# A change to a kernel

A Trainium2 kernel in Tile. Each change is traced through the code before it is run; then its result is given, and at the end why.

## The inputs

From the reference program:

~~~python
D_MODEL = 1024
BATCH = 1
SEQ = 128
DEPTH = 2
DEC_BATCH = 1
DEC_SEQ = 512
PAST_LEN = 256
GRID_W = 64
N_MIXERS = 2
N_NA_LAYERS = (DEPTH + 1) // 2
N_SSM_LAYERS = DEPTH // 2
NA_HEADS = 16
HEAD_DIM = D_MODEL // NA_HEADS
ATTN_SCALE = HEAD_DIM ** -0.5
WIN_R = 8
WIN_C = 16
Q_BLOCK_C = 16
KEY_BLOCK_C = 2 * WIN_C
ATTN_Q_BLOCK = 128
SSM_GROUP = 16
SSM_GROUPS = D_MODEL // SSM_GROUP
SSM_STATE = 64
N_DIR = 2
D_FF = -(-8 * D_MODEL // (3 * 256)) * 256
N_MOD = 6
EPS = 1e-6
kernel_name = "hybrid_natten_s5_diffusion_step"
~~~

The reference program's inputs, by name, type and shape:

~~~text
x_prompt: float32 [1, 128, 1024]
x_sample: float32 [1, 512, 1024]
cache_k: float32 [1, 1, 256, 16, 64]
cache_v: float32 [1, 1, 256, 16, 64]
state_ssm_re: float32 [1, 1, 2, 64, 64]
state_ssm_im: float32 [1, 1, 2, 64, 64]
c: float32 [1, 1024]
c_ctx: float32 [1024]
norm_mix: float32 [2, 1024]
norm_ffn: float32 [2, 1024]
ada_w: float32 [2, 1024, 6144]
ada_b: float32 [2, 6144]
na_w_qkv: float32 [1, 1024, 3072]
na_w_o: float32 [1, 1024, 1024]
na_q_gain: float32 [1, 64]
na_k_gain: float32 [1, 64]
na_rpb: float32 [1, 16, 15, 31]
ssm_lambda_re: float32 [1, 2, 64, 64]
ssm_lambda_im: float32 [1, 2, 64, 64]
ssm_log_step: float32 [1, 2, 64]
ssm_b_re: float32 [1, 2, 64, 64, 16]
ssm_b_im: float32 [1, 2, 64, 64, 16]
ssm_c_re: float32 [1, 2, 64, 16, 64]
ssm_c_im: float32 [1, 2, 64, 16, 64]
ssm_d: float32 [1, 1024]
ssm_w_glu: float32 [1, 1024, 2048]
ffn_w1: float32 [2, 1024, 2816]
ffn_w3: float32 [2, 1024, 2816]
ffn_w2: float32 [2, 2816, 1024]
~~~

## The kernel

This version passes the check below. Parts that the changes do not touch are left out, as marked.

~~~python
# ... lines 1 to 3 stand in the diff
import concourse.bass as bass
import concourse.tile as tile
from concourse import mybir
from concourse.masks import make_identity
F32 = mybir.dt.float32
F32R = mybir.dt.float32r
BF16 = mybir.dt.bfloat16
F16 = mybir.dt.float16
I32 = mybir.dt.int32
# ... lines 13 to 15 left out
PSUM = bass.MemoryType.PSUM
DRAM = bass.MemoryType.DRAM
P = 128
D = 1024
KT = D // P
NTOK = 640
HALF = 320
NCTX = 128
HEADS = 16
HD = 64
NPAIR = HEADS // 2
# ... lines 27 to 31 left out
GROUPS = 64
GC = 16
TC = 8
GT = P // GC
NST = 64
NCOL = 81
WROW = 82
NPW = 9
LC = 16
# ... lines 41 to 50 left out
BW = 2 * 648 + 16
NP = 96
SH, SC, GA = 0, 1, 2
# ... lines 54 to 56 left out
JOB = 40
def tail_order(n, tail=4):
    r = [(m, h) for m in range(n - tail) for h in range(2)]
    return r + [(m, h) for h in range(2) for m in range(n - tail, n)]
def head_order(n, head=2):
    return [(m, h) for h in range(2) for m in range(head)] + [(m, h) for m in range(head, n) for h in range(2)]
def psplit(ap):
    v = ap.rearrange("p (t j) -> p t j", j=LC + LL)
    return ((0, v[:, :, 0:LC]), (1, v[:, :, LC:]))
class Kernel:
    def __init__(self, tc, a, o, dbg=None, stop=None):
        self.tc, self.nc, self.a, self.o, self.dbg, self.stop = tc, tc.nc, a, o, dbg or {}, stop
    def load_w(self, src, nk):
        nc = self.nc
        raw = self.wraw.tile([P, KT, P], F32, tag="wraw", name="wraw")
        nc.sync.dma_start(raw[:, :nk, :], src)
        pool, tag = self.wsets[self.wi % len(self.wsets)]
        self.wi += 1
        wh = pool.tile([P, KT, P], F32R, tag="wh" + tag, name="wh")
        wl = pool.tile([P, KT, P], F32R, tag="wl" + tag, name="wl")
        nc.scalar.activation(wh[:, :nk, :], raw[:, :nk, :], AF.Copy)
        nc.vector.tensor_tensor(wl[:, :nk, :], raw[:, :nk, :], wh[:, :nk, :], op=ALU.subtract)
        return wh, wl
    def wpool(self, es, name, raw, sets):
        self.wraw = es.enter_context(self.tc.tile_pool(name=name + "r", bufs=raw, side="right", reuse_waits="tile"))
        p = es.enter_context(self.tc.tile_pool(name=name, bufs=1, side="right", reuse_waits="tile"))
        self.wsets = [(p, f"{name}{i}") for i in range(sets)]
        self.wi = 0
    def htiles(self, raw=False):
        tiles = [[self.hp.tile([P, 4 * 648], F32R, tag=tag, name=tag) for _ in range(2)] for tag in ("hh", "hl")]
        parts = [[t[k // 4][:, (k % 4) * 648 : (k % 4) * 648 + NTOK] for k in range(KT)] for t in tiles]
        return (parts, tiles) if raw else parts
    def btiles(self, n):
        parts = []
        for _ in range(2):
# ... lines 92 to 104 stand in the diff
        nc.scalar.activation(r0, ms, AF.Abs_reciprocal_sqrt, bias=self.eps, scale=1.0 / dim)
        t = pool.tile([P, n], F32, tag="rs_b", name="rs_b", bufs=1)
        nc.scalar.activation(t, r0, AF.Square)
        nc.vector.scalar_tensor_tensor(t, ms, dim * EPS, t, op0=ALU.add, op1=ALU.mult)
        nc.vector.tensor_scalar(t, t, -0.5 / dim, 1.5, op0=ALU.mult, op1=ALU.add)
        if mult is None:
            nc.vector.tensor_tensor(r0, t, r0, op=ALU.mult)
        else:
            nc.vector.scalar_tensor_tensor(r0, t, mult, r0, op0=ALU.mult, op1=ALU.mult)
        return r0
    def ada(self, layer, which, fts):
        nc = self.nc
        for ft in fts:
            raw = self.adap.tile([P, D], F32, tag="adaw", name="adaw")
            nc.sync.dma_start(raw, self.a["ada"][layer, which * KT + ft])
            for cond in range(2):
                junk = self.adap.tile([P, D], BF16, tag="adaj", name="adaj", bufs=1)
                nc.vector.scalar_tensor_tensor(
                    junk, raw, 1.0, self.cs[:, cond, :], op0=ALU.mult, op1=ALU.mult,
                    accum_out=self.macc[:, layer, which, ft, cond : cond + 1],
                )
            b = self.adab[:, layer, which, ft : ft + 1]
            dst = self.mod[:, layer, which, ft, :]
            src = self.macc[:, layer, which, ft, :]
            if which in (1, 4):
                gn = self.normg[:, layer, which // 3, ft : ft + 1]
                nc.vector.tensor_scalar(dst, src, b, 1.0, op0=ALU.add, op1=ALU.add)
                nc.vector.tensor_scalar(dst, dst, gn, None, op0=ALU.mult)
            else:
                nc.vector.tensor_scalar(dst, src, b, None, op0=ALU.add)
    def modcol(self, layer, which, ft, cond):
        return self.mod[:, layer, which, ft, cond : cond + 1]
# ... lines 137 to 141 left out
            s = self.npool.tile([P, HALF], F32, tag="xr", name="sq", bufs=4)
# ... lines 143 to 146 left out
        t = self.npool.tile([P, HALF], F32, tag="xr", name="xr", bufs=4)
        nc.vector.tensor_tensor(t, x, rs, op=ALU.mult)
        for c, ti in segs(t):
# ... lines 150 to 154 left out
    def split(self, hi, lo, x):
        self.nc.scalar.activation(hi, x, AF.Copy)
        self.nc.vector.tensor_tensor(lo, x, hi, op=ALU.subtract)
    def norm_ms(self, acc):
        ms = self.aux.tile([P, HALF], F32, tag="aux", name="ms")
        self.nc.tensor.matmul(ms, self.ones, acc, start=True, stop=True)
        return ms
    def norm_split(self, half, ms, xsrc, hh, hl, layer, sub, segs):
        c0 = half * HALF
        rs = self.rstd(self.npool, ms, HALF, float(D))
        for k in range(KT):
            h = self.modulate(xsrc(k, c0), rs, layer, sub, k, segs)
            self.split(hh[k][:, c0 : c0 + HALF], hl[k][:, c0 : c0 + HALF], h)
# ... lines 168 to 170 left out
        for (c, xi), (_, pi) in zip(psplit(xs), psplit(ps)):
# ... lines 172 to 177 left out
    def run(self):
        tc, nc, a = self.tc, self.nc, self.a
        with ExitStack() as es:
            pool = lambda name, bufs=1, **kw: es.enter_context(tc.tile_pool(name=name, bufs=bufs, **kw))
            cp = pool("const")
            self.dp = pool("dp", space=DRAM)
# ... lines 184 to 192 left out
            x0 = self.xp.tile([P, KT, NTOK], F32, tag="x", name="x0")
            self.cs = cp.tile([P, 2, D], F32, name="cs")
            self.adab = cp.tile([P, 2, 6, KT], F32, name="adab")
            nc.sync.dma_start(self.adab, a["ada_b"])
            self.normg = cp.tile([P, 2, 2, KT], F32, name="normg")
            nc.sync.dma_start(self.normg, a["norms"])
            self.macc = cp.tile([P, 2, 6, KT, 2], F32, name="macc")
# ... lines 200 to 217 stand in the diff
                self.ffn(0)
# ... lines 219 to 231 stand in the diff
                self.bg = iter(())
                self.ffn(1)
    def attention_layer(self, x0):
# ... lines 235 to 242 stand in the diff
            self.gain = self.ap.tile([P, P], F32, name="gain", bufs=1)
            self.gcol = self.ap.tile([P, 2], F32, name="gcol", bufs=1)
            self.mhalf = self.ap.tile([P, 8], F32, name="mhalf", bufs=1)
            nc.gpsimd.memset(self.mhalf, -0.5)
            self.h = self.htiles()
            jobs = [("qk", 0), ("v", 0), ("qk", 1)]
            for c in range(1, NPAIR // 2):
                jobs += [("qk", 2 * c), ("v", c), ("qk", 2 * c + 1)]
            self.jobs = iter(jobs)
# ... lines 252 to 272 stand in the diff
                        at += 1
                    if 0 <= i + 1 < n:
                        self.weigh(st[i + 1])
                    while at < to:
                        next(fill, None)
                        at += 1
                    if 0 <= i < n:
                        self.values(st[i], st.get(i - 1))
                    if i >= 0 and i % 10 in (1, 4, 7):
                        w = next(ada, None)
                        if w:
                            with tc.issue_after(self.mark.ins):
                                self.ada(0, w[0], (w[1],))
# ... lines 286 to 293 stand in the diff
        ct = self.ap.tile([P, KT, 2], F32, name="condt", bufs=1)
        nc.sync.dma_start(ct, a["cond_t"])
        cr = self.ap.tile([1, 2 * D], F32, tag="vp", name="condr", bufs=3)
        nc.sync.dma_start(cr, a["cond"])
        for k in range(0, KT, 2):
            nc.sync.dma_start(x0[:, k : k + 2, :], a["x_old"][:, k : k + 2, :])
        nc.sync.dma_start(self.gain, a["kgain"].broadcast_to([P, P]))
# ... lines 301 to 303 left out
        for i in range(4):
            ps = self.psT.tile([P, 512], F32, tag="pt", name="csps")
            nc.tensor.matmul(ps, self.ones[0:1, :], cr[:, i * 512 : (i + 1) * 512], start=True, stop=True)
            nc.scalar.activation(self.cs.rearrange("p c d -> p (c d)")[:, i * 512 : (i + 1) * 512], ps, AF.Silu)
        ms = [self.psS.tile([P, 512], F32, tag="s", name="ms") for _ in range(2)]
        for k in range(KT):
            sq = self.ap.tile([P, 2, NTOK], F32, tag="qkl", name="sq0")[:, 0, :]
            nc.scalar.activation(sq, x0[:, k, :], AF.Square)
            for i in range(2):
                nc.tensor.matmul(ms[i][:, :HALF], self.ones, sq[:, i * HALF : (i + 1) * HALF], start=(k == 0), stop=(k == KT - 1))
        self.ada(0, SC, range(2))
        sh = [self.mm.tile([P, 512], F32, tag="mm", name="shps") for _ in range(2)]
        for k in range(KT):
            raw = self.ap.tile([P, D], F32, tag="vp", name="adas", bufs=3)
            nc.sync.dma_start(raw, a["ada_sh"][k])
            for i in range(2):
                nc.tensor.matmul(sh[i][:2, :], ct[:, k, :], raw[:, i * 512 : (i + 1) * 512], start=(k == 0), stop=(k == KT - 1))
# ... lines 321 to 323 left out
        for i in range(2):
            nc.scalar.activation(row[:, i, :], sh[i][:2, :], AF.Copy)
        for k in range(KT):
            nc.tensor.transpose(tp[:, 2 * k : 2 * k + 2], row[:, k // 4, (k % 4) * P : (k % 4 + 1) * P], self.ident[:2, :2])
        nc.vector.tensor_tensor(
            self.mod[:, 0, SH], tp[:, : 2 * KT].rearrange("p (k c) -> p k c", c=2),
            self.adab[:, 0, SH].unsqueeze(2).broadcast_to([P, KT, 2]), op=ALU.add,
        )
        rs = self.ap.tile([P, 2, NTOK], F32, tag="qkh", name="rs0")
        r, t = rs[:, 0, :], rs[:, 1, :]
        for i in range(2):
            c = slice(i * HALF, (i + 1) * HALF)
            nc.scalar.activation(r[:, c], ms[i][:, :HALF], AF.Abs_reciprocal_sqrt, bias=self.eps, scale=1.0 / D)
            nc.scalar.activation(t[:, c], r[:, c], AF.Square)
            nc.vector.scalar_tensor_tensor(t[:, c], ms[i][:, :HALF], D * EPS, t[:, c], op0=ALU.add, op1=ALU.mult)
            nc.vector.tensor_scalar(t[:, c], t[:, c], -0.5 / D, 1.5, op0=ALU.mult, op1=ALU.add)
            nc.vector.tensor_tensor(r[:, c], t[:, c], r[:, c], op=ALU.mult)
        for k in range(KT):
# ... lines 342 to 349 stand in the diff
            for c, cols in ((0, slice(0, NCTX)), (1, slice(NCTX, NTOK))):
                nc.vector.tensor_scalar(
                    x0[:, k, cols], x0[:, k, cols], self.modcol(0, SC, k, c), self.modcol(0, SH, k, c), op0=ALU.mult, op1=ALU.add
                )
            self.split(h[0][k], h[1][k], x0[:, k, :])
            for t in range(5):
                self.token_matmuls(ps[t][:, :256], t, w, k)
        self.fetch()
        n = [self.qk_norm(ps[t][:, :256], 1) for t in range(2)]
        for t in range(5):
            self.qk_store(n.pop(0), t, 1, 0)
            if t < 3:
                n.append(self.qk_norm(ps[t + 2][:, :256], 1))
    def fetch(self):
        job = next(self.jobs, None)
        if job is None:
            return
        src = self.a["w_qk" if job[0] == "qk" else "w_v"][job[1]]
        w = [self.load_w(src[i], KT) for i in range(2)]
        v = lambda ap: ap.rearrange("p a b -> p (a b)").rearrange("p (k n) -> p k n", n=256)
        self.jw.append((job, [[v(w[i][part]) for i in range(2)] for part in range(2)]))
# ... lines 371 to 376 left out
    def projections(self, n):
        late = []
        for _ in range(n):
            self.fetch()
            (kind, i), w = self.jw.pop(0)
            if kind == "qk":
                self.jqk[i] = [self.ap.tile([P, 2, NTOK], F32R, tag=tag, name=tag) for tag in ("qkh", "qkl")]
            else:
                for pr in range(2):
                    self.jv[2 * i + pr] = self.ap.tile([P, 3, 10, P], BF16, tag="vp", name="vp", bufs=3)
            for t0, n in ((0, 2), (2, 2), (4, 1)):
                ps = self.mm.tile([P, 512], F32, tag="mm", name="qkps")
                for t in range(t0, t0 + n):
                    for k in range(KT):
                        self.token_matmuls(ps[:, (t - t0) * 256 : (t - t0 + 1) * 256], t, w, k)
                        yield
                    if late:
                        self.qk_store(*late.pop())
                if kind == "qk":
                    late.append((self.qk_norm(ps[:, : n * 256], n), t0, n, i))
                else:
                    self.v_split(i, ps[:, : n * 256].rearrange("p (t h d) -> p t h d", h=2, d=P), t0, n)
            if kind == "v":
                for pr in range(2):
                    self.v_rest(2 * i + pr)
        for _ in range(8):
            yield
        self.qk_store(*late.pop())
# ... lines 405 to 416 left out
        nc.vector.tensor_tensor(v(y), v(ps), ss.unsqueeze(2).broadcast_to([P, g, HD]), op=ALU.mult)
        return y
    def qk_store(self, y, t0, n, hp):
# ... lines 420 to 428 left out
        for i in range(2):
            hi, lo = (d[:, i, t0 * P : (t0 + n) * P] for d in self.jqk[hp])
            src, g = tq[:, i * n * P : (i + 1) * n * P], self.gcol[:, i : i + 1]
# ... lines 432 to 437 left out
        nc.vector.tensor_tensor(rr, src, dst(0), op=ALU.subtract)
        nc.scalar.activation(dst(1), rr, AF.Copy)
        nc.vector.tensor_tensor(dst(2), rr, dst(1), op=ALU.subtract)
# ... lines 441 to 456 left out
    def scores(self, hp, b, j):
# ... lines 458 to 501 left out
    def values(self, u, before):
# ... lines 503 to 512 left out
        for t, v in enumerate(vt):
# ... lines 514 to 519 left out
        nc.scalar.activation(u["otok"][:, j * HD : (j + 1) * HD], o, AF.Copy, scale=u["sm"][:, 2:3])
    def turn(self, u, ot):
# ... lines 522 to 524 left out
        if b < 0:
            dst = ot[:, hp, :].rearrange("p (t j) -> p t j", t=TC)[:, :, 0:LC]
            src = pt.rearrange("p (j t) -> p t j", t=TC)
            nc.scalar.activation(dst, src, AF.Copy)
        else:
            for g in range(2):
# ... lines 531 to 570 stand in the diff
            g = self.htiles()
            w = {}
            for f, half in head_order(nf, 2 if ci == 0 else 0):
# ... lines 574 to 599 stand in the diff
                        self.sumsq_add(self.acc[half], x[:, m, c0 : c0 + HALF], m == 0)
                    else:
# ... lines 602 to 610 stand in the diff
        e.tensor_tensor(outr, outr, tmp, op=ALU.subtract)
        e.tensor_tensor(outi, ar, bi, op=ALU.mult)
        e.tensor_tensor(tmp, ai, br, op=ALU.mult)
        e.tensor_tensor(outi, outi, tmp, op=ALU.add)
    def trig_arg(self, out, th, t):
        e = self.nc.vector
        e.tensor_scalar(t, th, INV2PI, MAGIC, op0=ALU.mult, op1=ALU.add)
        e.tensor_scalar(t, t, -MAGIC, None, op0=ALU.add)
        for i, c in enumerate((PI_A, PI_B, PI_C)):
            e.scalar_tensor_tensor(out, t, -c, out if i else th, op0=ALU.mult, op1=ALU.add)
        e.tensor_scalar(out, out, PI32, -PI32, op0=ALU.min, op1=ALU.max)
    def exp(self, out, x, t, r, i):
        e = self.nc.vector
        e.tensor_scalar(x, x, 88.0, -87.0, op0=ALU.min, op1=ALU.max)
        e.tensor_scalar(t, x, 1.0 / math.log(2.0), MAGIC, op0=ALU.mult, op1=ALU.add)
        e.tensor_scalar(t, t, -MAGIC, None, op0=ALU.add)
        for n, c in enumerate((LN2_A, LN2_B)):
            e.scalar_tensor_tensor(r, t, -c, r if n else x, op0=ALU.mult, op1=ALU.add)
        e.tensor_scalar(t, t, 127.0, float(1 << 23), op0=ALU.add, op1=ALU.mult)
# ... lines 630 to 644 left out
        e.tensor_scalar(u, mag, float(TC), None, op0=ALU.mult)
# ... lines 646 to 648 left out
        e.tensor_scalar(th, th, float(TC), None, op0=ALU.mult)
# ... lines 650 to 654 left out
        nc.scalar.activation(are, t, AF.Sin, bias=self.halfpi, scale=-1.0)
        nc.scalar.activation(c8, u, AF.Sin, bias=self.halfpi, scale=-1.0)
# ... lines 657 to 672 left out
    def ssm_prep(self):
        nc, a = self.nc, self.a
        sp, e = self.sp, nc.vector
        G, L = GROUPS, 2 * NST
        are, aim, fre, fim, _, c8, s8 = (self.lt[:, i] for i in range(7))
# ... lines 678 to 681 left out
        for k in range(TC):
            ps = self.aux.tile([P, 512], F32, tag="aux", name="zT")
# ... lines 684 to 720 left out
        for ct in range(KT):
# ... lines 722 to 735 left out
    def rotations(self, g0, c8, s8):
        nc, sp = self.nc, self.sp
# ... lines 738 to 744 left out
        while n < LL:
            tmp = sp.tile([P, GT, 32], F32, tag="etmp", name="etmp")[:, :, :n]
            br, bi = (en[:, i, :, n : n + 1].broadcast_to([P, GT, n]) for i in range(2))
# ... lines 748 to 751 left out
    def store_rotations(self, ct, et):
        nc = self.nc
        g0 = ct * GT
# ... lines 755 to 763 left out
    def input_matrices(self, ct, h, qd):
        nc, a, sp = self.nc, self.a, self.sp
# ... lines 766 to 773 left out
    def chunk_outputs(self, ct, h, pt, fe):
        nc, a, sp, e = self.nc, self.a, self.sp, self.nc.vector
# ... lines 776 to 782 left out
        br, bi = (cb[:, 0, i].unsqueeze(2).broadcast_to(full) for i in range(2))
# ... lines 784 to 798 left out
    def chunk_response(self, ct, h, c, dcol):
        nc, sp, e = self.nc, self.sp, self.nc.vector
# ... lines 801 to 803 left out
        dm = sp.tile([48, n, GC], F32, tag="dm", name="dm")
        e.tensor_tensor(
            dm[32:48], self.ident[32:48, 32:48].unsqueeze(1).broadcast_to([GC, n, GC]),
            dcol[32:48, gs : gs + n].unsqueeze(2).broadcast_to([GC, n, GC]), op=ALU.mult,
        )
        td = self.dp.tile([GC, n, (2 * TC - 1) * GC], F32, tag="td", name="td", bufs=2)
        kk = sp.tile([48, n, NPW * GC], F32, tag="o", name="kk")
        for j in range(0, n, 2):
            ps = self.aux.tile([P, 512], F32, tag="aux", name="kkps")
            for g in range(j, j + 2):
                for i in range(2):
                    nc.tensor.matmul(
                        ps[:48, (g - j) * 144 : (g - j + 1) * 144], bb[:, i, g].rearrange("p k c -> p (k c)"),
                        co[:, i, g].rearrange("p k c -> p (k c)"), start=(i == 0), stop=(i == 1),
                    )
            nc.scalar.activation(kk[:, j : j + 2].rearrange("p g n -> p (g n)"), ps[:48, :288], AF.Copy)
        both = kk[32:48, :, 128:144]
        e.tensor_tensor(both, both, dm[32:48], op=ALU.add)
        nc.sync.dma_start(td[:, :, 0 : 7 * GC], kk[16:32, :, GC : 8 * GC])
        nc.sync.dma_start(td[:, :, 7 * GC : 8 * GC], both)
        nc.sync.dma_start(td[:, :, 8 * GC :], kk[0:16, :, 0 : 7 * GC])
# ... lines 825 to 860 stand in the diff
            s0 = rp.tile([P, 2, GROUPS], F32, name="s0")
            nc.sync.dma_start(s0, a["ssm_s0"])
            fin = rp.tile([P, 2, GROUPS], F32, name="fin")
            dmask = rp.tile([P, WROW], F32, name="dmask")
# ... lines 865 to 879 stand in the diff
                nc.sync.dma_start(bt, self.bd[ct])
                et = mp.tile([P, 2, NX], F32, tag="et", name="et", bufs=2)
                nc.sync.dma_start(et, self.ed[ct].rearrange("p i g c -> p i (g c)"))
                cm = mp.tile([P, 2, 2, GT // 2, P], F32, tag="cm", name="cm")
# ... lines 884 to 907 stand in the diff
                vs = []
                for i in range(2):
                    nc.scalar.activation(w[i][:NST, LC + 1 : NW : WROW], s0[:NST, i, g0 : g0 + GT], AF.Copy)
                    nc.scalar.activation(w[i][NST:, WROW : NW + 1 : WROW], s0[NST:, i, g0 : g0 + GT], AF.Copy)
                    v = mp.tile([P, NW + 1], F32, tag=f"v{i}", name="v")
                    nc.vector.tensor_tensor_scan(v[:NST, 1:], dc[:NST, :NW], w[i][:NST, :NW], 0.0, op0=ALU.mult, op1=ALU.add)
                    nc.vector.tensor_tensor_scan(v[NST:, NW - 1 :: -1], dc[NST:, NW:0:-1], w[i][NST:, NW:0:-1], 0.0, op0=ALU.mult, op1=ALU.add)
                    nc.scalar.activation(fin[:NST, i, g0 : g0 + GT], v[:NST, LC + 1 : NW : WROW], AF.Copy)
# ... lines 916 to 932 stand in the diff
                zv = zg.rearrange("p (b g) t j -> p b g t j", b=2)[:, :, :, ct % 2, :]
                nc.scalar.activation(zv[:, :, :, :LC], yv[:, :, :, :LC], AF.Gelu_apprx_tanh)
                nc.scalar.activation(zv[:, :, :, LC:], yv[:, :, :, LC + 1 : NCOL], AF.Gelu_apprx_tanh)
                if ct % 2:
                    zc = mp.tile([P, TC, 2, LC + LL], F32, tag="zc", name="zc")
                    for t in range(TC):
                        nc.sync.dma_start(zc[:, t].rearrange("p k j -> p (k j)"), zg[t * GC : (t + 1) * GC].rearrange("p g k j -> p g (k j)"))
# ... lines 940 to 972 stand in the diff
def perm_layer0():
    s = np.arange(512).reshape(8, 8, 8).transpose(1, 0, 2).reshape(-1)
    return np.concatenate([np.arange(128), 128 + s])
def perm_layer1():
    p = np.arange(128).reshape(LC, TC)
    s = 128 + np.arange(512).reshape(LL, TC)
    return np.concatenate([p, s], 0).T.reshape(-1)
def bias_index():
    idx = np.full((3, 2, 8, 8, 4, 8, 8), 15 * 31, np.int64)
    for kind, blk in enumerate((0, 1, 3)):
# ... lines 983 to 988 left out
        dc = np.clip(kcol - qcol, -15, 15)
        idx[kind] = np.where(ok, (kr - r + 7) * 31 + dc + 15, 15 * 31)
# ... lines 991 to 993 left out
def layout(i):
    fp, p0, p1 = perm_features(), perm_layer0(), perm_layer1()
    x = np.concatenate([i["x_prompt"][0], i["x_sample"][0]], 0)[:, fp]
    r = {}
    xt = lambda p: np.ascontiguousarray(x[p].T.reshape(KT, P, NTOK).transpose(1, 0, 2))
# ... lines 999 to 1012 left out
    r["w_o"] = wtiles(i["na_w_o"][0][:, fp], KT, KT)
# ... lines 1014 to 1023 left out
    r["w_glu"] = wtiles(i["ssm_w_glu"][0][fp].reshape(D, 2, D)[:, :, fp].reshape(D, 2 * D), KT, 2 * KT)
# ... lines 1025 to 1064 left out
~~~

## The check

Each version is built for the chip and then run in the instruction-level simulator with its race detector on. The run must end, and the outputs must be finite and agree with the reference within bounds. A version can fail by a data race, a semaphore race, a deadlock, NaN or inf, wrong values, a read of memory that it has not written, or a refusal by the build. The simulator fills memory that was never written with NaN and refuses most reads of bytes that still belong to an earlier tile. Tile gives a tile its slot at its first write; tiles of one tag take their slots in the order in which the code first writes them, while other ready work may be reordered; a deadlock over slots is found when the kernel is built. The race detector takes semaphore waits and drains, with what follows from them, as order. Queue order serves between TensorE's matmuls and transposes, except in the row-tile case below; on another engine it does not order a compute instruction's write after an earlier compute instruction's read, whatever the distance. It also counts as data races, when nothing orders them, two engines on one PSUM bank and 32-partition quadrant, reads included; two matmuls from different row tiles of one tiling mode into one bank and quadrant; and two Pool instructions in which different Q7 cores both read or both write the same 16 partitions, the cores being counted from each operand's start partition. A wait on an engine's compute instruction covers its earlier compute instructions. Most reads of SBUF or PSUM bytes last written under another tensor's name are refused, padding included.

## Change 1, to the kernel above

~~~diff
--- before.py
+++ after.py
@@ -1,3 +1,4 @@
+import itertools
 import math
 from contextlib import ExitStack
 import numpy as np
@@ -92,13 +93,16 @@
             t = [self.bp.tile([P, BW], F32R, tag="b", name="bt") for _ in range((n + 1) // 2)]
             parts.append([t[k // 2][:, (k % 2) * 648 : (k % 2) * 648 + NTOK] for k in range(n)])
         return parts
-    def linear(self, ps, w, h, nk, c0, n):
-        nc = self.nc
-        i = 0
-        for k in range(nk):
-            for x, y in ((0, 0), (0, 1), (1, 0)):
-                nc.tensor.matmul(ps, w[x][:, k, :], h[y][k][:, c0 : c0 + n], start=(i == 0), stop=(i == 3 * nk - 1))
-                i += 1
+    def linear(self, ps, w, h, nk, c0, ks=None):
+        for k in range(nk) if ks is None else ks:
+            for i, (x, y) in enumerate(((0, 0), (0, 1), (1, 0))):
+                self.nc.tensor.matmul(
+                    ps, w[x][:, k, :], h[y][k][:, c0 : c0 + HALF],
+                    start=(k == 0 and i == 0), stop=(k == nk - 1 and i == 2),
+                )
+    def bank(self, name):
+        self.bi = (self.bi + 1) % len(self.banks)
+        return self.banks[self.bi].tile([P, HALF], F32, tag="mm", name=name)
     def rstd(self, pool, ms, n, dim, mult=None):
         nc = self.nc
         r0 = pool.tile([P, n], F32, tag="rs_a", name="rs_a", bufs=1)
@@ -200,18 +204,21 @@
             self.mod = cp.tile([P, 2, 6, KT, 2], F32, name="mod")
             self.lt = cp.tile([P, 7, GROUPS], F32, name="lt")
             self.e16 = cp.tile([P, 2, GROUPS], F32, name="e16")
+            self.bi = 0
             with ExitStack() as l0:
-                self.adap = l0.enter_context(tc.tile_pool(name="adap", bufs=2, side="right"))
+                right = lambda name, bufs, l=l0: l.enter_context(tc.tile_pool(name=name, bufs=bufs, side="right", reuse_waits="tile"))
+                psum = lambda name, bufs: l0.enter_context(tc.tile_pool(name=name, bufs=bufs, space=PSUM))
                 self.wpool(l0, "w0", 2, 4)
-                ot = self.attention_layer(x0)
-            with ExitStack() as l0:
-                self.adap = l0.enter_context(tc.tile_pool(name="adapf", bufs=1, side="right", reuse_waits="tile"))
-                self.wpool(l0, "wf", 2, 4)
+                self.mm = psum("mm", 2)
+                with ExitStack() as l1:
+                    self.adap = right("adap", 2, l1)
+                    self.attention_layer(x0)
+                self.adap = right("adapf", 1)
                 self.accp, self.bp = pool("accp", 2, reuse_waits="tile"), pool("bp", 8, reuse_waits="tile")
-                self.npool = l0.enter_context(tc.tile_pool(name="npool", bufs=2, side="right", reuse_waits="tile"))
-                self.sp = l0.enter_context(tc.tile_pool(name="sp", bufs=1, side="right", reuse_waits="tile"))
-                with tc.tile_pool(name="mmo", bufs=7, space=PSUM) as self.mm:
-                    self.attention_out(ot)
+                self.npool, self.sp = right("npool", 2), right("sp", 1)
+                self.banks = [psum("mmf", 4)] * 4 + [self.mm] * 2
+                self.aux = psum("auxf", 2)
+                self.attention_out()
                 if self.stop == "attn":
                     return
                 self.bg = self.ssm_prep()
@@ -219,13 +226,18 @@
             self.dump("x2", self.x)
             if self.stop == "ffn0":
                 return
-            z = self.ssm_layer()
             with ExitStack() as l1:
-                self.adap = l1.enter_context(tc.tile_pool(name="adap1", bufs=2))
-                self.npool = l1.enter_context(tc.tile_pool(name="npool1", bufs=2))
-                self.wpool(l1, "w1", 3, 5)
-                with tc.tile_pool(name="mmg", bufs=7, space=PSUM) as self.mm:
-                    self.glu(z)
+                right = lambda name, bufs: l1.enter_context(tc.tile_pool(name=name, bufs=bufs, side="right", reuse_waits="tile"))
+                self.wraw = right("w1r", 3)
+                self.ssm_layer()
+                self.adap, self.npool = right("adap1", 2), right("npool1", 2)
+                p = right("w1", 1)
+                self.wsets = [(p, f"w1{i}") for i in range(6)]
+                self.wi = 0
+                psum = lambda name, bufs: l1.enter_context(tc.tile_pool(name=name, bufs=bufs, space=PSUM))
+                self.banks = [psum("mmg", 6)] * 6
+                self.aux = psum("auxg", 2)
+                self.glu()
                 self.dump("x3", self.x)
                 if self.stop == "ssm":
                     return
@@ -235,8 +247,7 @@
         tc, nc, a = self.tc, self.nc, self.a
         with ExitStack() as es:
             pool = lambda name, bufs=1, **kw: es.enter_context(tc.tile_pool(name=name, bufs=bufs, **kw))
-            self.mm = pool("mm", 3, space=PSUM)
-            self.psS = pool("psS", 2, space=PSUM)
+            self.psS = pool("psS", 3, space=PSUM)
             self.psT = pool("psT", 2, space=PSUM)
             self.aux = pool("aux", 1, space=PSUM)
             self.ap = pool("ap", 2)
@@ -252,21 +263,24 @@
             self.jw, self.jqk, self.jv = [], {}, {}
             self.start(x0)
             ot = self.xp.tile([P, NPAIR, NTOK], F32, tag="x", name="ot")
-            fill = self.projections(len(jobs) - 1)
+            fill = itertools.chain(self.projections(len(jobs) - 1), self.out_start(ot))
             ada = iter([(wh, ft) for ft in range(KT) for wh in (GA, 4, 3)])
             units = [(hp, b, j) for hp in range(NPAIR) for b in range(-1, 4) for j in range(2)]
             n = len(units)
             goal = [0]
             for i in range(n):
-                goal.append(goal[-1] + (5 if i // 10 % 2 == 0 else 7))
+                goal.append(goal[-1] + ((5, 7)[i // 10 % 2] if i < n - 10 else 2))
             at, st = -JOB, {}
+            self.turned = []
             with tc.manual_schedule(engines={nc.tensor.engine}):
-                for i in range(-2, n + 1):
-                    to = -JOB // 2 * (i == -2) if i < 0 else goal[min(i + 1, len(goal) - 1)]
-                    if i + 2 < n:
-                        st[i + 2] = self.scores(*units[i + 2])
+                for i in range(-3, n + 1):
+                    to = (-24, -12, 0)[i + 3] if i < 0 else goal[min(i + 1, len(goal) - 1)]
+                    if i + 3 < n:
+                        st[i + 3] = self.scores(*units[i + 3])
                     if i > 0 and units[i - 1][2]:
                         self.turn(st[i - 1], ot)
+                        if i % 10 == 0:
+                            self.turned.append(i // 10 - 1)
                     half = at + (to - at) // 2
                     while at < half:
                         next(fill, None)
@@ -286,8 +300,10 @@
                     if i == 1:
                         with tc.high_priority(offset=-4000):
                             self.ssm_lambda(self.ap)
+                for _ in fill:
+                    pass
+                self.out_split(ot)
             self.dump("ot", ot)
-            return ot
     def start(self, x0):
         nc, a = self.nc, self.a
         h = self.h
@@ -342,8 +358,8 @@
             nc.vector.tensor_tensor(x0[:, k, :], x0[:, k, :], r, op=ALU.mult)
         (kind, i), w = self.jw.pop(0)
         self.jqk[0] = [self.ap.tile([P, 2, NTOK], F32R, tag=tag, name=tag) for tag in ("qkh", "qkl")]
-        ps = [self.mm.tile([P, 512], F32, tag="mm", name="qkps") for _ in range(3)]
-        ps += [self.psS.tile([P, 512], F32, tag="s", name="qkps") for _ in range(2)]
+        ps = [self.mm.tile([P, 512], F32, tag="mm", name="qkps") for _ in range(2)]
+        ps += [self.psS.tile([P, 512], F32, tag="s", name="qkps") for _ in range(3)]
         for k in range(KT):
             if k > 1:
                 self.ada(0, SC, (k,))
@@ -531,40 +547,53 @@
                 dst = ot[:, hp, :].rearrange("p (c j) -> p c j", c=TC)[:, :, LC:].rearrange("p c (r g) -> p c r g", g=8)[:, :, :, 2 * b + g]
                 src = pt[:, g * 64 : (g + 1) * 64].rearrange("p (r c) -> p c r", c=8)
                 nc.scalar.activation(dst, src, AF.Copy)
-    def attention_out(self, ot):
-        nc, a = self.nc, self.a
-        o = self.htiles()
-        for k in range(KT):
-            self.split(o[0][k], o[1][k], ot[:, k, :])
+    def out_split(self, ot):
+        while self.turned:
+            k = self.turned.pop(0)
+            self.split(self.out[0][k], self.out[1][k], ot[:, k, :])
+    def out_start(self, ot):
+        self.out = self.htiles()
+        self.ow = {0: self.load_w(self.a["w_o"][0], KT)}
+        while len(self.turned) < NPAIR - 1:
+            yield
+        self.out_split(ot)
+        self.ops = {}
+        for half in range(2):
+            self.ops[half] = self.mm.tile([P, HALF], F32, tag="mm", name="mmps")
+            for k in range(KT - 1):
+                self.linear(self.ops[half], self.ow[0], self.out, KT, half * HALF, (k,))
+                yield
+    def attention_out(self):
+        nc, a, o = self.nc, self.a, self.out
         x = self.xp.tile([P, KT, NTOK], F32, tag="x", name="x1")
         self.x = x
         for k in range(0, KT, 2):
             nc.sync.dma_start(x[:, k : k + 2, :], a["x_new"][:, k : k + 2, :])
         self.acc = [self.accp.tile([P, HALF], F32, tag="acc", name="acc") for _ in range(2)]
-        w = {}
+        self.fh = self.btiles(KT)
+        w = self.ow
         for m, half in tail_order(KT):
+            c0 = half * HALF
             if m not in w:
                 w[m] = self.load_w(a["w_o"][m], KT)
-            c0 = half * HALF
-            ps = self.mm.tile([P, HALF], F32, tag="mm", name="mmps")
-            self.linear(ps, w[m], o, KT, c0, HALF)
+            if m == 0:
+                ps = self.ops[half]
+                self.linear(ps, w[m], o, KT, c0, (KT - 1,))
+            else:
+                ps = self.bank("mmps")
+                self.linear(ps, w[m], o, KT, c0)
             self.residual(x, m, c0, ps, GA, 0)
             self.sumsq_add(self.acc[half], x[:, m, c0 : c0 + HALF], m == 0)
+            if m == KT - 1:
+                self.ffn_norm(0, half)
         self.dump("x1", x)
+    def ffn_norm(self, layer, half):
+        self.norm_split(half, self.norm_ms(self.acc[half]), lambda k, c: self.x[:, k, c : c + HALF], *self.fh, layer, 1, psplit)
     def ffn(self, layer):
-        tc = self.tc
-        with tc.tile_pool(name="mmf", bufs=6, space=PSUM) as self.mm, \
-                tc.tile_pool(name="auxf", bufs=2, space=PSUM) as self.aux:
-            self.ffn_body(layer)
-    def ffn_body(self, layer):
-        nc, a, x = self.nc, self.a, self.x
-        h = self.btiles(KT)
-        acc, self.acc = self.acc, [self.accp.tile([P, HALF], F32, tag="acc", name="acc") for _ in range(2 * (1 - layer))]
-        for half in range(2):
-            ms = self.norm_ms(acc[half])
-            self.norm_split(half, ms, lambda k, c: x[:, k, c : c + HALF], h[0], h[1], layer, 1, psplit)
+        nc, a, x, h = self.nc, self.a, self.x, self.fh
+        self.acc = [self.accp.tile([P, HALF], F32, tag="acc", name="acc") for _ in range(2 * (1 - layer))]
         self.ada(layer, 5, range(KT))
-        todo = [(1, wh, ft) for wh in (SC, SH) for ft in range(KT)] if layer == 0 else []
+        todo = [(wh, ft) for wh in (SC, SH, GA, 4) for ft in range(KT)] if layer == 0 else []
         f0 = 0
         for ci, nf in enumerate(FF_CHUNKS):
             last = ci == len(FF_CHUNKS) - 1
@@ -574,26 +603,25 @@
                 if f not in w:
                     w[f] = [self.load_w(a[f"w{i}_{layer}"][f0 + f], KT) for i in (1, 3)]
                 c0 = half * HALF
-                p1 = self.mm.tile([P, HALF], F32, tag="mm", name="p1")
-                p3 = self.mm.tile([P, HALF], F32, tag="mm", name="p3")
-                self.linear(p1, w[f][0], h, KT, c0, HALF)
-                self.linear(p3, w[f][1], h, KT, c0, HALF)
+                p1 = self.bank("p1")
+                p3 = self.bank("p3")
+                self.linear(p1, w[f][0], h, KT, c0)
+                self.linear(p3, w[f][1], h, KT, c0)
                 s = self.npool.tile([P, HALF], F32, tag="xr", name="silu", bufs=4)
                 nc.scalar.activation(s, p1, AF.Silu)
                 nc.vector.tensor_tensor(s, s, p3, op=ALU.mult)
                 self.split(g[0][f][:, c0 : c0 + HALF], g[1][f][:, c0 : c0 + HALF], s)
                 next(self.bg, None)
-                if half:
-                    for l, wh, ft in todo[:1]:
-                        self.ada(l, wh, (ft,))
-                    todo = todo[1:]
+                if half and todo:
+                    wh, ft = todo.pop(0)
+                    self.ada(1, wh, (ft,))
             w = {}
             for m, half in tail_order(KT, 4 if last else 0):
                 if m not in w:
                     w[m] = self.load_w(a[f"w2_{layer}"][m, :, f0 : f0 + nf, :], nf)
                 c0 = half * HALF
-                ps = self.mm.tile([P, HALF], F32, tag="mm", name="p2")
-                self.linear(ps, w[m], g, nf, c0, HALF)
+                ps = self.bank("p2")
+                self.linear(ps, w[m], g, nf, c0)
                 self.residual(x, m, c0, ps, 5, layer)
                 if last:
                     if layer == 0:
@@ -602,9 +630,15 @@
                         nc.sync.dma_start(self.o["y"][:, m, c0 : c0 + HALF], x[:, m, c0 : c0 + HALF])
                 if half:
                     next(self.bg, None)
+                    if todo and m % 2:
+                        wh, ft = todo.pop(0)
+                        self.ada(1, wh, (ft,))
+                if last and layer == 0 and m == KT - 1:
+                    self.ssm_input(half)
             f0 += nf
-        for _ in self.bg:
-            pass
+            if ci == 1:
+                for _ in self.bg:
+                    pass
     def cmul(self, e, outr, outi, ar, ai, br, bi, tmp, neg=False):
         e.tensor_tensor(outr, ar, br, op=ALU.mult)
         e.tensor_tensor(tmp, ai, bi, op=ALU.mult)
@@ -825,36 +859,37 @@
         lags = (2 * TC - 1) * GC
         win = bass.AP(tensor=td.tensor, offset=td.offset + (TC - 1) * GC, ap=[[lags, GC * n], [-GC, TC], [1, P]])
         nc.sync.dma_start(self.md[ct, h].rearrange("(t c) g j -> (c g) t j", c=GC), win)
+    def ssm_input(self, half):
+        nc, x = self.nc, self.x
+        if half == 0:
+            self.ut = [[self.bp.tile([P, BW], F32, tag="b", name=name) for _ in range(KT // 2)] for name in ("u", "uu")]
+            self.u = [t[:, : 2 * 648].rearrange("p (t k j) -> p t k j", t=TC, k=2) for t in self.ut[0]]
+            for i in range(KT // 2):
+                nc.gpsimd.memset(self.u[i][:, :, :, LC], 0.0)
+                nc.gpsimd.memset(self.ut[1][i][:, 2 * 648 :], 0.0)
+        u = self.u
+        c0 = half * HALF
+        rs = self.rstd(self.npool, self.norm_ms(self.acc[half]), HALF, float(D))
+        for k in range(KT):
+            t = self.npool.tile([P, HALF], F32, tag="xr", name="xr", bufs=4)
+            nc.vector.tensor_tensor(t, x[:, k, c0 : c0 + HALF], rs, op=ALU.mult)
+            dst = u[k // 2][:, 4 * half : 4 * half + 4, k % 2, :]
+            for (c, ti), di in zip(psplit(t), (dst[:, :, :LC], dst[:, :, LC + 1 :])):
+                nc.scalar.activation(di, ti, AF.Identity, bias=self.modcol(1, SH, k, c), scale=self.modcol(1, SC, k, c))
+            if k % 2:
+                for t in range(4 * half, 4 * half + 4):
+                    dst = self.ut[1][k // 2][t * GC : (t + 1) * GC, : 2 * 648].rearrange("p (g n) -> p g n", g=GT)
+                    nc.sync.dma_start(dst, u[k // 2][:, t].rearrange("p k j -> p (k j)"))
     def ssm_layer(self):
-        tc, nc, a, x = self.tc, self.nc, self.a, self.x
+        tc, nc, a = self.tc, self.nc, self.a
         NW = GT * WROW
         NX = GT * NCOL
+        uu = lambda g, ct: self.ut[1][ct // 2][:, (g * 2 + ct % 2) * NCOL : (g * 2 + ct % 2) * NCOL + NP]
+        u = self.u
         with ExitStack() as es:
             pool = lambda name, bufs=1, **kw: es.enter_context(tc.tile_pool(name=name, bufs=bufs, **kw))
             mp, rp = pool("mp"), pool("rp")
-            self.npool = pool("npools", 2)
             psa = pool("psa", 1, space=PSUM)
-            self.aux = pool("auxs", 1, space=PSUM)
-            tiles = [[self.bp.tile([P, BW], F32, tag="b", name=name) for _ in range(KT // 2)] for name in ("u", "uu")]
-            u = [t[:, : 2 * 648].rearrange("p (t k j) -> p t k j", t=TC, k=2) for t in tiles[0]]
-            uu = lambda g, ct: tiles[1][ct // 2][:, (g * 2 + ct % 2) * NCOL : (g * 2 + ct % 2) * NCOL + NP]
-            for i in range(KT // 2):
-                nc.gpsimd.memset(u[i][:, :, :, LC], 0.0)
-                nc.gpsimd.memset(tiles[1][i][:, 2 * 648 :], 0.0)
-            for half in range(2):
-                c0 = half * HALF
-                ms = self.norm_ms(self.acc[half])
-                rs = self.rstd(self.npool, ms, HALF, float(D))
-                for k in range(KT):
-                    t = self.npool.tile([P, HALF], F32, tag="xr", name="xr", bufs=1)
-                    nc.vector.tensor_tensor(t, x[:, k, c0 : c0 + HALF], rs, op=ALU.mult)
-                    dst = u[k // 2][:, 4 * half : 4 * half + 4, k % 2, :]
-                    for (c, ti), di in zip(psplit(t), (dst[:, :, :LC], dst[:, :, LC + 1 :])):
-                        nc.vector.tensor_scalar(di, ti, self.modcol(1, SC, k, c), self.modcol(1, SH, k, c), op0=ALU.mult, op1=ALU.add)
-                    if k % 2:
-                        for t in range(4 * half, 4 * half + 4):
-                            dst = tiles[1][k // 2][t * GC : (t + 1) * GC, : 2 * 648].rearrange("p (g n) -> p g n", g=GT)
-                            nc.sync.dma_start(dst, u[k // 2][:, t].rearrange("p k j -> p (k j)"))
             if "u" in self.dbg:
                 for k in range(KT):
                     nc.sync.dma_start(self.dbg["u"][:, k].rearrange("p (t j) -> p t j", t=TC), u[k // 2][:, :, k % 2, :])
@@ -865,15 +900,15 @@
             nc.gpsimd.memset(dmask, 1.0)
             nc.gpsimd.memset(dmask[:, 0:1], 0.0)
             nc.gpsimd.memset(dmask[:, LC + 1 : LC + 2], 0.0)
-            wt = [[rp.tile([P, NW + 1], F32, name=f"w{i}{j}") for j in range(2)] for i in range(2)]
-            xt = [rp.tile([P, NX + 16], F32, name=f"x{i}") for i in range(2)]
-            for i in range(2):
-                nc.gpsimd.memset(xt[i][:, NX:], 0.0)
-                for j in range(2):
-                    nc.gpsimd.memset(wt[i][j], 0.0)
+            w = [rp.tile([P, NW + 1], F32, name=f"w{i}") for i in range(2)]
+            xt = [[rp.tile([P, NX + 16], F32, name=f"x{i}{j}") for j in range(2)] for i in range(2)]
             dc = rp.tile([P, NW + 1], F32, name="dec")
             nc.gpsimd.memset(dc[:, NW:], 0.0)
-            z, zt = self.htiles(True)
+            for i in range(2):
+                nc.gpsimd.memset(w[i], 0.0)
+                for j in range(2):
+                    nc.gpsimd.memset(xt[i][j][:, NX:], 0.0)
+            self.z, zt = self.htiles(True)
             for ct in range(KT):
                 g0 = ct * GT
                 bt = mp.tile([P, 2, GT, 2 * NST], F32, tag="bt", name="bt", bufs=2)
@@ -884,24 +919,21 @@
                 nc.sync.dma_start(cm.rearrange("p h i g j -> p h (i g j)"), self.cd[ct].rearrange("h p i g j -> p h (i g j)"))
                 mt = mp.tile([P, GT, P], F32, tag="mt", name="mt")
                 nc.sync.dma_start(mt.rearrange("p (h g) j -> p h g j", h=2), self.md[ct].rearrange("h p g j -> p h g j"))
-                nc.gpsimd.tensor_tensor(
-                    dc[:, :NW].rearrange("p (g c) -> p g c", g=GT), self.lt[:, 4, g0 : g0 + GT].unsqueeze(2).broadcast_to([P, GT, WROW]),
-                    dmask.unsqueeze(1).broadcast_to([P, GT, WROW]), op=ALU.mult,
-                )
+                for g in range(GT):
+                    nc.scalar.activation(dc[:, g * WROW : (g + 1) * WROW], dmask, AF.Copy, scale=self.lt[:, 4, g0 + g : g0 + g + 1])
                 ps = []
                 for i in range(2):
                     s = psa.tile([P, 2, 512], F32, tag=f"s{i}", name="sps")
                     for g in range(GT):
                         nc.tensor.matmul(s[:, g // 4, (g % 4) * NP : (g % 4 + 1) * NP], bt[:, i, g], uu(g, ct), start=True, stop=True)
                     ps.append(s[:, :, : 4 * NP].rearrange("p b (g c) -> p b g c", c=NP)[:, :, :, :NCOL])
-                w = wt[ct % 2]
                 v4 = lambda ap: ap.rearrange("p (b g c) -> p b g c", b=2, c=NCOL)
                 g3 = lambda ap: ap.rearrange("p (g c) -> p g c", g=GT)
                 w3 = [g3(w[i][:, :NW])[:, :, 1:] for i in range(2)]
                 cs, sn = et[:, 0, :], et[:, 1, :]
                 for i in range(2):
-                    t1 = mp.tile([P, NX], F32, tag="t1", name="t1", bufs=2)
-                    t2 = mp.tile([P, NX], F32, tag="t2", name="t2", bufs=2)
+                    t1 = mp.tile([P, NX], F32, tag="t1", name="t1")
+                    t2 = mp.tile([P, NX], F32, tag="t2", name="t2")
                     nc.vector.tensor_tensor(v4(t1), ps[i], v4(cs), op=ALU.mult)
                     nc.vector.tensor_tensor(v4(t2), ps[1 - i], v4(sn), op=ALU.mult)
                     nc.vector.tensor_tensor(w3[i], g3(t1), g3(t2), op=(ALU.subtract if i else ALU.add))
@@ -916,17 +948,19 @@
                     nc.scalar.activation(fin[NST:, i, g0 : g0 + GT], v[NST:, 0:NW:WROW], AF.Copy)
                     vs.append(g3(v[:, :NW])[:, :, 1:])
                 for i in range(2):
-                    t1 = mp.tile([P, NX], F32, tag="t1", name="t1", bufs=2)
-                    xo = xt[i][:, :NX]
-                    nc.vector.tensor_tensor(g3(xo), vs[i], g3(cs), op=ALU.mult)
-                    nc.vector.tensor_tensor(g3(t1), vs[1 - i], g3(sn), op=ALU.mult)
-                    nc.vector.scalar_tensor_tensor(xo, xo, 1.0 if i == 0 else -1.0, t1, op0=ALU.mult, op1=ALU.subtract)
+                    for j, e in enumerate((cs, sn)):
+                        nc.vector.scalar_tensor_tensor(
+                            g3(xt[i][j][:, :NX]), vs[i ^ j], -1.0 if i or j else 1.0, g3(e), op0=ALU.mult, op1=ALU.mult
+                        )
                 y = psa.tile([P, 2, 512], F32, tag="y", name="y")
                 for g in range(GT):
                     yo = y[:, g // 4, (g % 4) * NP : (g % 4 + 1) * NP]
                     nc.tensor.matmul(yo, mt[:, g], uu(g, ct), start=True, stop=False)
                     for i in range(2):
-                        nc.tensor.matmul(yo, cm[:, g // 4, i, g % 4], xt[i][:, g * NCOL : g * NCOL + NP], start=False, stop=(i == 1))
+                        for j in range(2):
+                            nc.tensor.matmul(
+                                yo, cm[:, g // 4, i, g % 4], xt[i][j][:, g * NCOL : g * NCOL + NP], start=False, stop=(i == 1 and j == 1)
+                            )
                 if ct % 2 == 0:
                     zg = mp.tile([P, GT, 2, LC + LL], F32, tag="zg", name="zg")
                 yv = y[:, :, : 4 * NP].rearrange("p b (g c) -> p b g c", c=NP)
@@ -940,33 +974,47 @@
                     k = ct - 1
                     v = lambda t: t[k // 4][:, (k % 4) * 648 : (k % 4 + 2) * 648].rearrange("p (k n) -> p k n", k=2)[:, :, :NTOK].rearrange("p k (t j) -> p t k j", t=TC)
                     self.split(v(zt[0]), v(zt[1]), zc)
-            fo = mp.tile([P, 2, GROUPS], F32, tag="t1", name="fo", bufs=2)
-            ft = mp.tile([P, GROUPS], F32, tag="t2", name="ft", bufs=2)
+            fo = mp.tile([P, 2, GROUPS], F32, tag="t1", name="fo")
+            ft = mp.tile([P, GROUPS], F32, tag="t2", name="ft")
             self.cmul(nc.gpsimd, fo[:, 0], fo[:, 1], fin[:, 0], fin[:, 1], self.e16[:, 0], self.e16[:, 1], ft)
             nc.sync.dma_start(self.o["st_re"], fo[:, 0])
             nc.sync.dma_start(self.o["st_im"], fo[:, 1])
-        return z
-    def glu(self, z):
-        nc, a, x = self.nc, self.a, self.x
+            self.gw = {0: [self.load_b(a["w_glu"][i * KT]) for i in (0, 1)]}
+    def load_b(self, src):
+        nc = self.nc
+        raw = self.wraw.tile([P, KT, P], F32, tag="wraw", name="wraw")
+        nc.sync.dma_start(raw, src)
+        w = [self.bp.tile([P, BW], F32R, tag="b", name="bw")[:, : KT * P].rearrange("p (k n) -> p k n", n=P) for _ in range(2)]
+        self.split(w[0], w[1], raw)
+        return w
+    def glu(self):
+        nc, a, x, z, w = self.nc, self.a, self.x, self.z, self.gw
         self.acc = [self.accp.tile([P, HALF], F32, tag="acc", name="acc") for _ in range(2)]
-        self.ada(1, GA, range(KT))
-        w = {}
-        for m, half in tail_order(KT, 2):
+        todo = list(range(KT))
+        early = {}
+        for half in range(2):
+            early[half] = [self.bank(n) for n in ("pg", "pv")]
+            for i in range(2):
+                self.linear(early[half][i], w[0][1 - i], z, KT, half * HALF, range(KT - 2))
+        for m, half in tail_order(KT, 3):
             if m not in w:
                 w[m] = [self.load_w(a["w_glu"][i * KT + m], KT) for i in range(2)]
             c0 = half * HALF
-            pv = self.mm.tile([P, HALF], F32, tag="mm", name="pv")
-            pg = self.mm.tile([P, HALF], F32, tag="mm", name="pg")
-            self.linear(pg, w[m][1], z, KT, c0, HALF)
-            self.linear(pv, w[m][0], z, KT, c0, HALF)
+            pg, pv = early[half] if m == 0 else [self.bank(n) for n in ("pg", "pv")]
+            ks = range(KT - 2, KT) if m == 0 else None
+            self.linear(pg, w[m][1], z, KT, c0, ks)
+            self.linear(pv, w[m][0], z, KT, c0, ks)
             s = self.npool.tile([P, HALF], F32, tag="xr", name="sig", bufs=4)
             nc.scalar.activation(s, pg, AF.Sigmoid)
             nc.vector.tensor_tensor(s, s, pv, op=ALU.mult)
             self.residual(x, m, c0, s, GA, 1)
             self.sumsq_add(self.acc[half], x[:, m, c0 : c0 + HALF], m == 0)
-            if half:
-                self.ada(1, 4, (m,))
+            if half == 0:
                 self.ada(1, 3, (m,))
+            if m == KT - 2 and half == 0:
+                self.fh = self.btiles(KT)
+            if m == KT - 1:
+                self.ffn_norm(1, half)
 def perm_features():
     p = np.arange(D).reshape(KT, GT, GC)
     return np.ascontiguousarray(p.transpose(0, 2, 1)).reshape(-1)
~~~

### Trace

1. Hunks in order.
 - `linear` takes `ks` and derives start/stop from k; `bank` cycles `self.banks`, tag "mm".
 - `run`: PSUM pool `mm` (2) outlives attention, then `mmf` 4 + `auxf` 2; one `w0` weight pool; the second half opens `w1r` before `ssm_layer`, then `w1` with 6 sets, `mmg` 6, `auxg` 2.
 - Attention: `psS` 3, lookahead 3, new `goal`, `out_start` chained after projections, `turned` list.
 - `start`: 2 `mm` + 3 `psS` banks.
 - `attention_out`/`ffn`: `ops`, `fh`, `ffn_norm`, a longer `todo`, early `ssm_input`, `bg` drained at `ci == 1`.
 - SSM: single `w`, four `xt`, ACT-made `dc`, `t1`/`t2` one slot, `load_b` in `bp`.
 - `glu`: early groups, tail 3, `fh` allocated inside.

2. PSUM banks. Attention: mm 2 + psS 3 + psT 2 + aux 1 = 8. FFN 0: mm 2 + mmf 4 + auxf 2 = 8, after psS/psT/aux close. SSM: `psa` has s0, s1, y, each [P,2,512] F32 = 2 banks, total 6. Glu: 6 + 2 = 8. All fit.

3. Does lookahead 3 starve `psS`? In iteration i, `scores(i+3)` comes before `weigh(st[i+1])`, so even if each tile were held until `weigh`, only i+1, i+2 and i+3 would be live: three slots. `weigh(i)` was traced in iteration i-1. The bodies of `scores` and `weigh` are left out, so other tiles they allocate cannot be counted. The visible count closes.

4. Are q/k stored before the earlier `scores`? Projection job v0 takes nexts 1-40, qk1 41-80. A group is stored on the resume after the next group's first 8 yields: tokens t0,t1 at next 65 (at=25), t2,t3 at 81 (at=41), t4 at 89 (at=49). Unit 10 (hp 1, b=-1) is scored at i=7, when at=goal[7]=35 ≥ 25. Unit 12 (b=0) is scored at i=9, at=45 ≥ 41. Unit 16 comes at i=13, at=71 ≥ 49. For hp 2 the last store is at 89, and unit 20 is scored at i=17 with at=99. The pattern repeats every 120. The last pair: qk7's stores fall at 385, 401 and 409; unit 70 at i=67 has at=395, unit 72 at i=69 has 405, unit 76 comes after 410. `v1` is finished at 121, and `values(20)` follows the fill to goal[21]=125+. The beginning runs (-24,-12,0), 40 nexts in all, so v0 is ready for i=0. Closed.

5. `out_start`. Projections use 448 yields; next 449 (at=409, i=69) enters it. `self.out` is made after the last projection matmul is traced, so the `hh`/`hl` slots of `self.h` can come free. `turned` gets hp 6 at i=70, after unit 69's `turn`; length 7 releases `out_split`, which reads complete `ot` planes 0-6. Two `ops` tiles take the two `mm` slots, whose projection users are all earlier. The 14 linears finish, at the latest, in `for _ in fill`. hp 7 is appended at i=80 and split by the last `out_split`. k=7 is added in `attention_out` with start false, stop true, and each group has its own bank. No cycle.

6. Weight sets. Jobs load 24 times, so w_o[0] takes set 0. tail_order(8) keeps m=4..7 live, four of four sets. In glu, m=5,6,7 need 6 sets: m=5 uses 2,3, m=6 uses 4,5, m=7 uses 0,1. No overlap among live weights.

7. Do the `bp` tiles fit eight slots? `fh` is 8, last read by p1/p3 of the last chunk. `ut` (8) first writes come in the last w2 loop, later. `load_b` makes 4 tiles after all ct; the u tiles have been copied out by then and the uu tiles read. Glu's `fh` (8 tiles) is asked for at (6, half 0); `gw` was last read at m=0. Release always precedes in trace order.

8. Are `mod` values ready? `todo` has 32 items. The eight-column `g` and 22 f-tiles force at least three chunks; if there are three, 22 pops plus 12 for odd m make 34. SC and SH are the first 16, well before the last `ssm_input`. GA and 4 are both finished by the end of chunk three. `ada(1,3,m)` runs at half 0, before `ffn_norm(1,0)` at m=7. If `FF_CHUNKS` had more parts there would be more pops. `bg` ends after chunk index 1, before the SSM reads its DRAM products.

9. `ssm_input(half)` runs at m=KT-1 after `sumsq_add`, so acc[half] is complete. HALF = 4×80 fits `dst[:, 4*half..]`, and the memset covers column LC, so the DMA of all 81 columns reads written bytes. `uu` reads end at 15·81+96=1311 ≤ 1312, with 1296..1311 memset. Identity computes scale·in + bias with [P,1] operands, which the Trainium skill's ScalarE page allows; it equals the former multiply-add.

10. SSM algebra. Old: x0 = v0·cs − v1·sn, x1 = −v1·cs − v0·sn. New: (0,0) +v0·cs; (0,1) −v1·sn; (1,0) −v1·cs; (1,1) −v0·sn. PSUM sums the pairs with the same `cm`. The highest column read is 7·81+96=663 of 664, and every tail is memset. In `y`, groups share a bank but run one after another, so the clearing of has_written by each start (the Trainium skill's PSUM page) hurts no open group. `dc` is dmask times lt per g, as before. The single `w` gets every non-constant column rewritten each ct; Tile orders that against the scans.

11. Glu early: `early[half][0]` uses w[0][1] (gate) for k 0-5, then `ks`=6,7 finishes it; start only at k=0, stop at k=7. Four of six banks are held; m=0 frees them before m=1 cycles round.

12. SBUF in `ssm_layer`, bytes per partition. Known constants 12544, plus about 1088 for ones, ident and two columns; x 20480 if one slot (two would have overfilled the old kernel); hp 41472 with two slots; bp 41984; accp 2560: 120128. mp: bt 16384, et 10368, cm 8192, mt 4096, t1+t2 5184, v 5312, zg 5120, zc 5120 = 59776. rp: 512+512+352+5312+10624+2656 = 19968. w1r 12288. Sum 212160 against about 208 KiB (about 212,800), a margin of about 650. Lines 184 to 192 are left out, so constants are partly estimated. The old sum is 208896. Glu: 120128 + w1 49152 + w1r 12288 + adap1 10240 + npool1 about 7680 = 199488. It fits, narrowly in the SSM part.

13. Pool nesting: `adap` on l1 is above `w0` on the right side and closes before `adapf`; `w1r` stays under adap1, npool1, w1. Last in, first out holds.

14. Weighing: no fault was found. The riskiest new demand is SBUF during `ssm_layer`, closed by the slots dropped from `t1`, `t2` and `w` and by the removed `npools` pool; the riskiest new access is the earlier `scores` of odd pairs, closed by at=45 against 41 for unit 12. The forecast is a pass, with the remaining doubt on unseen constants and the unseen tiles of `scores`.

Verdict before the run: it passes the check (chance of passing: 80 in 100).

### Result

The version passed the check.

## Why change 1 passed

A near version read memory that it had not written, or went out of bounds:

~~~text
RuntimeError: Attempt to read data for sbuf tensor hh_5835 (id: 723) accessed memory that's potentially conflicting with
  - hh_115 (line 87, 
~~~

From that version to this one:

~~~diff
--- before.py
+++ after.py
@@ -272,5 +272,5 @@
                 goal.append(goal[-1] + ((5, 7)[i // 10 % 2] if i < n - 10 else 2))
             at, st = -JOB, {}
-            self.out, ready = None, []
+            self.turned = []
             with tc.manual_schedule(engines={nc.tensor.engine}):
                 for i in range(-3, n + 1):
@@ -281,7 +281,5 @@
                         self.turn(st[i - 1], ot)
                         if i % 10 == 0:
-                            ready.append(i // 10 - 1)
-                    if self.out and ready:
-                        self.out_split(ot, ready)
+                            self.turned.append(i // 10 - 1)
                     half = at + (to - at) // 2
                     while at < half:
@@ -305,5 +303,5 @@
                 for _ in fill:
                     pass
-                self.out_split(ot, ready)
+                self.out_split(ot)
             self.dump("ot", ot)
     def start(self, x0):
@@ -550,12 +548,14 @@
                 src = pt[:, g * 64 : (g + 1) * 64].rearrange("p (r c) -> p c r", c=8)
                 nc.scalar.activation(dst, src, AF.Copy)
-    def out_split(self, ot, pairs):
-        while pairs:
-            k = pairs.pop(0)
+    def out_split(self, ot):
+        while self.turned:
+            k = self.turned.pop(0)
             self.split(self.out[0][k], self.out[1][k], ot[:, k, :])
     def out_start(self, ot):
         self.out = self.htiles()
         self.ow = {0: self.load_w(self.a["w_o"][0], KT)}
-        yield
+        while len(self.turned) < NPAIR - 1:
+            yield
+        self.out_split(ot)
         self.ops = {}
         for half in range(2):
~~~

The place most easily broken is the first `linear` in `out_start`, because `self.out` is filled only by `out_split`. Projections yield 11·40 + 8 = 448 times, so next 449 enters `out_start` in trip 69, and next 450 falls in the same trip, which runs `at` from 405 to 410.

The passing code holds next 450 at `while len(self.turned) < NPAIR - 1: yield`. In trip 70 `turn` finishes pair 6 and `self.turned` reaches seven entries. Next 451 then runs `self.out_split(ot)` for planes 0 to 6 before any matmul is emitted.

The near version had one bare `yield` there. Its splits came from `if self.out and ready:`, tested earlier in the trip, so in trip 69 `self.out` was still `None`. Next 450 therefore emitted `linear` for k=0 ahead of any split, and plane 0 was read unwritten. The message fits: `hh_5835`, likely the first new `hh` tile, was read over bytes of `hh_115`, likely a tile of `self.h`.

The rule, most reads of bytes still belonging to an earlier tile are refused, comes from the check, and the message shows such a refusal; the order comes from the code.

Pair 7 is split by the last `out_split`, before `attention_out` reads k=7.

On a chip. No chip run of this version is shown, and a pass in the simulator leaves that open.

The trace in hindsight. Step 5 decided it: "length 7 releases `out_split`" is the line that the near run shows to be needed.

Step 4 has a false ground: "40 nexts in all, so v0 is ready for i=0". The 40th next only emits v0's last matmuls; the last `v_split` and `v_rest` run on next 41, inside trip 0, before `values`. The conclusion stands.

Step 14 ranks "the earlier `scores` of odd pairs" as the riskiest access; the near run points to the `out_start` reads.

Step 3 rested on left-out `scores` and `weigh`. Step 12 guessed part of the constants and one x slot; its sums recount. The pass settles that space and slots suffice for the build.

To carry over. When a generator that fills matmul gaps starts reading tiles written elsewhere in the loop, count the trip of its first read against the trip that first writes those tiles, and check that the gate precedes the read in the order the code emits them.
